# A change to a kernel

A Trainium2 kernel in raw Bass. Each change is traced through the code before it is run; then its result is given, and at the end why.

## The inputs

From the reference program:

~~~python
D_MODEL = 1024
BATCH = 1
SEQ = 2048
DEPTH = 1
CHUNK = 64
ROPE_THETA = 10000.0
A_HEADS = 8
A_KV_HEADS = 2
A_HEAD_DIM = 64
A_WINDOW = 128
A_WINDOW_CHUNKS = A_WINDOW // CHUNK
B_HEADS = 4
B_HEAD_DIM = 64
B_V_DIM = 2 * B_HEAD_DIM
Q_BLOCK = 128
N_GROUPS = 4
EXPERTS_PER_GROUP = 8
N_EXPERTS = N_GROUPS * EXPERTS_PER_GROUP
TOP_K = 2
EXPERT_FF = 512
ALPHA = (2.0 * DEPTH) ** 0.25
BETA = (8.0 * DEPTH) ** -0.25
LN_EPS = 1e-5
RMS_EPS = 1e-5
NEG_INF = -1e30
A_Q_W = A_HEADS * A_HEAD_DIM
A_KV_W = A_KV_HEADS * A_HEAD_DIM
B_QK_W = B_HEADS * 2 * B_HEAD_DIM
B_V_W = B_HEADS * B_V_DIM
GATE_W = 2 * D_MODEL
IN_SIZES = [A_Q_W, A_KV_W, A_KV_W, B_QK_W, B_QK_W, B_V_W, GATE_W]
IN_W = sum(IN_SIZES)
IN_SPLITS = [int(v) for v in np.cumsum(IN_SIZES[:-1])]
kernel_name = 'hybrid_swa_sink_diffattn_hmoe_deepnorm'
_drawn_inputs = setup_inputs
def setup_inputs(seed: int = 0) -> dict:
    key = jax.random.key(seed)
    ks = jax.random.split(key, 24)
    L, D = DEPTH, D_MODEL
    f32 = jnp.float32
    nrm = lambda k, shape, std: (jax.random.normal(k, shape, f32) * std)
    x = jax.random.normal(ks[0], (BATCH, SEQ, D), f32)
    offs = jax.random.randint(ks[1], (BATCH, 1), 0, 1024, dtype=jnp.int32)
    positions = (jnp.arange(SEQ, dtype=jnp.int32)[None, :] + offs).astype(jnp.int32)
    return {
        'x': x,
        'positions': positions,
        'w_in': nrm(ks[2], (L, D, IN_W), D ** -0.5),
        'b_gate': nrm(ks[3], (L, GATE_W), 0.02),
        'sinks': nrm(ks[4], (L, A_HEADS), 0.5),
        'lambda_q1': nrm(ks[5], (L, B_HEAD_DIM), 0.1),
        'lambda_k1': nrm(ks[6], (L, B_HEAD_DIM), 0.1),
        'lambda_q2': nrm(ks[7], (L, B_HEAD_DIM), 0.1),
        'lambda_k2': nrm(ks[8], (L, B_HEAD_DIM), 0.1),
        'subln_g': 1.0 + nrm(ks[9], (L, B_V_DIM), 0.02),
        'w_proj_a': nrm(ks[10], (L, A_Q_W, D), BETA * A_Q_W ** -0.5),
        'w_proj_b': nrm(ks[11], (L, B_V_W, D), BETA * B_V_W ** -0.5),
        'w_out': nrm(ks[12], (L, D, D), BETA * D ** -0.5),
        'ln1_g': 1.0 + nrm(ks[13], (L, D), 0.02),
        'ln1_b': nrm(ks[14], (L, D), 0.02),
        'w_group': nrm(ks[15], (L, D, N_GROUPS), D ** -0.5),
        'b_group': nrm(ks[16], (L, N_GROUPS), 0.01),
        'w_router': nrm(ks[17], (L, D, N_EXPERTS), D ** -0.5),
        'b_router': nrm(ks[18], (L, N_EXPERTS), 0.01),
        'w_gate_up': nrm(ks[19], (L, N_EXPERTS, D, 2 * EXPERT_FF), D ** -0.5),
        'w_down': nrm(ks[20], (L, N_EXPERTS, EXPERT_FF, D), BETA * EXPERT_FF ** -0.5),
        'ln2_g': 1.0 + nrm(ks[21], (L, D), 0.02),
        'ln2_b': nrm(ks[22], (L, D), 0.02),
    }
def setup_inputs(seed=0):
    import zlib
    import numpy as np
    out = dict(_drawn_inputs(seed))
    spreads = {}
    factors = {'b_gate': 8.0,
     'sinks': 200.0,
     'lambda_q1': 176.275,
     'lambda_k1': 3.495,
     'lambda_q2': 4.37,
     'lambda_k2': 5.533,
     'subln_g': 20.618,
     'b_group': 22.554,
     'b_router': 15.597,
     'ln2_g': 20.683,
     'ln2_b': 21.381,
     'w_proj_a': 4.61}
    for name, (base, spread) in spreads.items():
        noise = np.random.default_rng([zlib.crc32(name.encode()), seed]).standard_normal(out[name].shape)
        drawn = base * np.exp(spread * noise) if base else spread * noise
        out[name] = __import__('jax').numpy.asarray(drawn.astype(out[name].dtype))
    for name, factor in factors.items():
        out[name] = (out[name] * factor).astype(out[name].dtype)
    return out
~~~

## The kernel

This version passes the check below. Parts that the changes do not touch are left out, as marked.

~~~python
import math
from contextlib import ExitStack
import numpy as np
import concourse.bass as bass
from concourse import mybir
from concourse.alu_op_type import AluOpType as ALU
F32 = mybir.dt.float32
F32R = mybir.dt.float32r
I32 = mybir.dt.int32
ACT = mybir.ActivationFunctionType
AX = mybir.AxisListType
P = 128
SEQ = 2048
D = 1024
KD = D // P
NT = SEQ // P
# ... lines 17 to 21 left out
B_HEADS = 4
BV = 128
# ... lines 24 to 27 left out
ALPHA = 2.0 ** 0.25
EPS = 1e-5
# ... lines 30 to 36 left out
QKV = A_Q + 2 * A_K + 2 * B_QK + B_V
GATE = 2 * D
BANK = 512
# ... lines 40 to 42 left out
VW = A_K + B_V
MAXT = (2 * SEQ) // P + NE - 1
class Phase:
# ... lines 46 to 51 left out
        done = self.ctx.__exit__(*a)
# ... lines 53 to 56 left out
    def sb(self, name, shape, dt=F32):
        return self.ctx.enter_context(self.nc.sbuf_tensor(f"{self.name}_{name}", shape, dt))
    def ps(self, name, shape, dt=F32):
        return self.ctx.enter_context(self.nc.psum_tensor(f"{self.name}_{name}", shape, dt))
    def sem(self, name):
        self.used.append(self.nc.alloc_semaphore(f"{self.name}_{name}"))
        return self.used[-1]
    def sems(self, name, n):
        return [self.sem(f"{name}{i}") for i in range(n)]
    def block(self):
        return self.ctx.enter_context(self.nc.Block())
def settled(eng, passed):
    eng.sem_inc(passed, 1)
def f(ap):
    return ap.bitcast(F32)
# ... lines 72 to 74 left out
        block = ph.block()
        @block.gpsimd
        def _(pool):
            nc.gpsimd.memset(ident[:], 0.0).then_inc(zeroed, 1)
            pool.wait_ge(zeroed, 1)
            nc.gpsimd.affine_select(out=ident[:], in_=ident[:], compare_op=ALU.not_equal, fill=1.0, base=0,
                                    pattern=[[-1, P]], channel_multiplier=1).then_inc(made, 1)
            pool.wait_ge(made, 1)
def prepare_phase(nc, w_in, positions, inv_freq, w_hi, w_lo, cos_t, sin_t, nsin_t):
    NB = 4
# ... lines 85 to 91 left out
        raw = ph.sb("raw", [P, NB, QKV])
        pos_i = ph.sb("pos_i", [P, NT], I32)
        pos_f = ph.sb("pos_f", [P, NT])
        inv = ph.sb("inv", [P, HALF])
# ... lines 96 to 99 left out
        w_loaded, w_his, w_los = ph.sems("w_loaded", NB), ph.sem("w_his"), ph.sems("w_los", NB)
        tables_in, table_step, angles, tables = ph.sem("tables_in"), ph.sem("table_step"), ph.sems("angles", 2), ph.sem("tables")
        tmp = ph.sb("tmp", [P, NT, HALF])
        block = ph.block()
# ... lines 104 to 107 left out
        def _(pool):
            for k in POOL_LOW:
                low(pool, nc.gpsimd, k)
        @block.sync
        def _(sp):
            with nc.allow_non_contiguous_dma("one position a partition"):
                sp.dma_start(pos_i[:], positions.rearrange("b (t p) -> p (b t)", p=P)).then_inc(tables_in, 16)
            sp.dma_start(inv[:], inv_freq.to_broadcast([P, HALF])).then_inc(tables_in, 16)
            for k in range(KD):
                if k >= NB:
                    sp.wait_ge(w_los[k % NB], k // NB)
                sp.dma_start(raw[:, k % NB, :], w_in[0, k * P:(k + 1) * P, 0:QKV]).then_inc(w_loaded[k % NB], 16)
        @block.scalar
        def _(act):
            for k in range(KD):
                act.wait_ge(w_loaded[k % NB], 16 * (k // NB + 1))
                nc.scalar.activation(w_hi[:, k, 0:QKV], raw[:, k % NB, :], ACT.Copy).then_inc(w_his, 1)
            for n, (table, reduced) in enumerate(((sin_t, red), (cos_t, turns))):
                act.wait_ge(angles[n], 1)
                nc.scalar.activation(table[:], reduced[:], ACT.Sin).then_inc(tables, 1)
            act.wait_ge(tables, 2)
            nc.scalar.activation(nsin_t[:], sin_t[:], ACT.Copy, scale=-1.0).then_inc(tables, 1)
            act.wait_ge(tables, 3)
# ... lines 131 to 164 left out
def project_phase(nc, x, w_hi, w_lo, cos_t, sin_t, nsin_t, ident, xt_hi, xt_lo, qk_hi, qk_lo, v_hi, v_lo):
    HX = D // 2
    with Phase(nc, "j") as ph:
        x_in = ph.sb("x_in", [P, 2, D])
        xh = ph.sb("xh", [P, 2, D], F32R)
        xl = ph.sb("xl", [P, 2, D], F32R)
        by_cos = ph.sb("by_cos", [P, 2, BANK])
        by_sin = ph.sb("by_sin", [P, 2, BANK])
        turned = ph.sb("turned", [P, 2, BANK])
# ... lines 174 to 177 left out
        pg = [ph.ps(f"pg{j}", [P, BANK]) for j in range(5)]
        pt = [ph.ps(f"pt{j}", [P, BANK]) for j in range(2)]
        px = ph.ps("px", [P, HX])
        x_loaded = ph.sems("x_loaded", 2)
        x_turned, x_hi, x_lo, x_stored = ph.sem("x_turned"), ph.sem("x_hi"), ph.sem("x_lo"), ph.sems("x_stored", 2)
        product = ph.sems("product", 5)
        v_hi_done, v_lo_done = ph.sem("v_hi_done"), ph.sem("v_lo_done")
        scaled, rotated = ph.sem("scaled"), ph.sem("rotated")
        transposed, qk_hi_done, qk_lo_done = ph.sem("transposed"), ph.sem("qk_hi_done"), ph.sem("qk_lo_done")
        stored = ph.sem("stored")
        block = ph.block()
        ROT = [j for j, g in enumerate(GROUPS) if g[1]]
        VOFF = {1: 0, 4: A_K}
        @block.sync
        def _(sp):
            def load(t, u):
                sp.dma_start(x_in[:, u, :], x[0, bass.ts(t, P), :]).then_inc(x_loaded[u], 16)
# ... lines 195 to 269 left out
        def _(pool):
            pool.sem_inc(rotated, 2)
            with pool.Fori(0, NT) as t:
                for r in range(4):
                    n, w = 4 * t + r, GROUPS[ROT[r]][1]
                    pool.wait_ge(scaled, n + 5)
                    pool.wait_ge(transposed, n + 1)
                    nc.gpsimd.tensor_tensor(turned[:, r % 2, 0:w], by_cos[:, r % 2, 0:w], by_sin[:, r % 2, 0:w],
                                            ALU.add).then_inc(rotated, 1)
# ... lines 279 to 320 left out
        def _(dve):
# ... lines 322 to 374 left out
                low(3)
# ... lines 376 to 474 stand in the diff
    GH = A_HEADS // A_KV
    assert A_KV == 2
    UNITS = A_KV * NT
    with Phase(nc, "a") as ph:
# ... lines 479 to 488 left out
        parts = ph.sb("parts", [P, A_KV, GH, 2, HD])
        o = ph.sb("o", [P, 2, A_KV, GH, HD])
        sink = ph.sb("sink", [P, A_KV, GH])
        mx, m, nb, se, den, inv, sums, diff = (ph.sb(n, [P, A_KV, GH]) for n in
                                               ("mx", "m", "nb", "se", "den", "inv", "sums", "diff"))
        raw = ph.sb("raw", [P, 2, D])
        mask_f = ph.sb("mask_f", [P, P + 2 * W])
        mask = ph.sb("mask", [P, P + 2 * W], F32R)
        bank = [ph.ps(f"s{g}", [P, GH // 2, BANK]) for g in range(A_KV)]
        tp = ph.ps("tp", [CHUNK, GH, P])
        tc = ph.ps("tc", [P, GH, P])
        po = [ph.ps(f"o{g}", [P, GH, 2, HD]) for g in range(A_KV)]
# ... lines 501 to 503 left out
        turned, t_hi, t_lo, pv, scaled = (ph.sem(n) for n in ("turned", "t_hi", "t_lo", "pv", "scaled"))
        added, stored = ph.sem("added"), ph.sems("stored", 2)
        w_in, w_his, w_los = ph.sems("w_in", 2), ph.sem("w_his"), ph.sem("w_los")
        block = ph.block()
# ... lines 508 to 569 left out
            def low_w(n):
                pool.wait_ge(w_his, n + 1)
                nc.gpsimd.tensor_tensor(w_lo[:, n, :], raw[:, n % 2, :], f(w_hi[:, n, :]), ALU.subtract).then_inc(w_los, 1)
# ... lines 573 to 661 left out
        def _(dve):
# ... lines 663 to 683 left out
            def unit(n, k, u, g, n0, tail):
# ... lines 685 to 694 left out
                if not n0:
                    dve.wait_ge(summed, 2 * n)
                    if g:
                        scale(n - 1, k, u, 0)
                    else:
                        scale(n - 1, k - (1 - u), 1 - u, 1)
            maxima(0, 0)
            maxima(1, 1)
# ... lines 703 to 709 stand in the diff
    AHEAD = 3
    groups = [(i * P + P + BANK - 1) // BANK for i in range(NQ)]
    before = [sum(groups[:i]) for i in range(NQ + 1)]
    GB = before[NQ]
    SB = MAPS * GB
    def keys(i, g):
        return slice(g * BANK, min((g + 1) * BANK, (i + 1) * P))
    steps = [(i, g) for i in range(NQ) for g in range(groups[i])]
    first_step = before[:NQ]
    scores_at, exps_at, combine_at = [[] for _ in steps], [[] for _ in steps], [[] for _ in steps]
    for n, (i, g) in enumerate(steps):
        if i + AHEAD < NQ:
            scores_at[n] += [(i + AHEAD, g)] + ([(i + AHEAD, g + 1)] if g + 1 == groups[i] < groups[i + AHEAD] else [])
        if i:
            combine_at[max(n - 2, first_step[i - 1])].append((i, g))
# ... lines 725 to 739 stand in the diff
        mall = ph.sb("mall", [P, AHEAD + 1, MAPS])
        nb = ph.sb("nb", [P, AHEAD + 1, MAPS])
        sums = ph.sb("sums", [P, AHEAD + 1, MAPS])
        inv = ph.sb("inv", [P, AHEAD + 1, MAPS])
        coef = ph.sb("coef", [P, AHEAD + 1])
# ... lines 745 to 749 left out
        mask_f = ph.sb("mask_f", [P, 2, P])
# ... lines 751 to 757 stand in the diff
        pv, scaled, added, stored = ph.sem("pv"), ph.sem("scaled"), ph.sem("added"), ph.sems("stored", 2)
        lam_loaded, lam_step, lam_ready, mask_step = ph.sem("lam_loaded"), ph.sem("lam_step"), ph.sem("lam_ready"), ph.sem("mask_step")
        maxed, inverted, coefed = ph.sem("maxed"), ph.sem("inverted"), ph.sem("coefed")
        block = ph.block()
        @block.sync
        def _(sp):
            for n, lam in enumerate(lambdas):
                sp.dma_start(lam_in[:, n, :], lam.to_broadcast([P, HD])).then_inc(lam_loaded, 16)
            with sp.Fori(0, B_HEADS) as h:
                sp.wait_ge(scores, SB * h + 1)
                for c in range(NCH):
                    cols = slice(c * BANK, (c + 1) * BANK)
                    def part(src, piece):
                        return src[bass.ds(h + piece, 1), :, cols].rearrange("a (m p) n -> p (a m) n", m=MAPS)
                    for half, q_src in ((0, qk_hi), (1, qk_lo)):
                        at_ = slice(half * HD, (half + 1) * HD)
# ... lines 774 to 785 stand in the diff
            pool.wait_ge(mask_step, 1)
            nc.gpsimd.memset(mask_f[0:1, 0, 0:CHUNK], 1.0).then_inc(mask_step, 1)
            nc.gpsimd.memset(mask_f[0:1, 1, CHUNK:P], NEG).then_inc(mask_step, 1)
            with pool.Fori(0, B_HEADS) as h:
                for i in range(NQ):
                    pool.wait_ge(scaled, NQ * h + i + 3)
                    if i >= 2:
                        pool.wait_ge(stored[i % 2], 16 * (NQ // 2 * h + i // 2))
                    nc.gpsimd.tensor_tensor(o[:, i % 2, :], parts[:, i % 2, 0, :], parts[:, i % 2, 1, :], ALU.add).then_inc(added, 1)
                    pool.wait_ge(added, NQ * h + i + 1)
                    pool.dma_start(ob[i * P:(i + 1) * P, bass.ds(h * BV, BV)], o[:, i % 2, :]).then_inc(stored[i % 2], 16)
                for u in range(2):
                    pool.wait_ge(stored[u], 16 * (NQ // 2) * (h + 1))
        @block.tensor
# ... lines 800 to 805 stand in the diff
                diag = ks.stop == (i + 1) * P
# ... lines 807 to 818 left out
            def turn(h, i, g):
                n = before[i] + g
                pe.wait_ge(combined, GB * h + n + 1)
# ... lines 822 to 843 stand in the diff
                for i in range(AHEAD):
                    for g in range(groups[i]):
                        scores_of(h, i, g)
                turn(h, 0, 0)
# ... lines 848 to 855 stand in the diff
            act.wait_ge(lam_step, 2)
            nc.scalar.activation(lam_exp[:], lam_sum[:], ACT.Exp).then_inc(lam_ready, 1)
            def exps(h, i, m):
                u, L = i % (AHEAD + 1), (i + 1) * P
                act.wait_ge(biased, NQ * h + i + 1)
                nc.scalar.activation(sc[:, u, m, 0:L], sc[:, u, m, 0:L], ACT.Exp, bias=nb[:, u, m:m + 1],
                                     scale=SCALE, accum_out=sums[:, u, m:m + 1]).then_inc(exped, 1)
# ... lines 863 to 893 stand in the diff
            nc.vector.tensor_tensor(lam_prod[:], lam_in[:, 0:4:2, :], lam_in[:, 1:4:2, :], ALU.mult).then_inc(lam_step, 1)
# ... lines 895 to 897 left out
            nc.vector.tensor_tensor(neg_lam[:], lam_exp[:, 1:2], lam_exp[:, 0:1], ALU.subtract).then_inc(lam_step, 1)
# ... lines 899 to 917 left out
            def invert(h, i):
# ... lines 919 to 922 left out
                nc.vector.reciprocal(inv[:, u, :], sums[:, u, :]).then_inc(inverted, 1)
            def weigh(h, i):
                u, k = i % (AHEAD + 1), NQ * h + i
                dve.wait_ge(inverted, k + 1)
                nc.vector.scalar_tensor_tensor(coef[:, u:u + 1], inv[:, u, 1:2], neg_lam[:], sums[:, u, 0:1],
# ... lines 928 to 942 stand in the diff
                        copies(h, i, g)
                    maximum(h, i)
                    bias(h, i)
                invert(h, 0)
                weigh(h, 0)
                combine(h, 0, 0)
# ... lines 949 to 955 stand in the diff
                        invert(h, j)
                    for j in copied_blocks:
                        bias(h, j)
# ... lines 959 to 962 left out
# ... lines 963 to 968 stand in the diff
        gt = ph.sb("gt", [P, 2, GATE])
        xin = ph.sb("xin", [P, 2, D])
# ... lines 971 to 973 left out
        pa = ph.sb("pa", [P, D])
        pb = ph.sb("pb", [P, D])
        y = ph.sb("y", [P, 2, D])
# ... lines 977 to 983 stand in the diff
        sd, rs = ph.sb("sd", [P, 1]), ph.sb("rs", [P, 1])
        pt = ph.ps("pt", [P, D])
        psa, psb, psw = ph.ps("psa", [P, D]), ph.ps("psb", [P, D]), ph.ps("psw", [P, D])
        passed = ph.sem("passed")
        vec_in, vec_step = ph.sem("vec_in"), ph.sem("vec_step")
# ... lines 989 to 993 left out
        gated_a, gated_b, mixed, y_done = (ph.sem(n) for n in ("gated_a", "gated_b", "mixed", "y_done"))
        var_done, sd_done, centred, affine = (ph.sem(n) for n in ("var_done", "sd_done", "centred", "affine"))
        out_step, stored = ph.sem("out_step"), ph.sems("stored", 2)
        block = ph.block()
# ... lines 998 to 1017 left out
            def load_x(t, u):
                sp.dma_start(xin[:, u, :], x[0, bass.ts(t, P), :]).then_inc(xin_in[u], 16)
# ... lines 1020 to 1035 left out
        def _(pe):
# ... lines 1037 to 1048 left out
            def step(t, k, u):
# ... lines 1050 to 1066 left out
                if is_tile(t - 1):
                    if is_tile(t - 2):
                        pe.wait_ge(y_done, t - 1)
                    product(psw, mh, ml, range(KD), KA + KB, w_done)
            pe.wait_ge(normed, 1)
            turn(oin[:, 0, :], ab_turned)
# ... lines 1073 to 1079 stand in the diff
                act.wait_ge(squared, t + 1)
                nc.scalar.activation(rt[:], ss[:], ACT.Sqrt, bias=eps[:], scale=1.0 / BV).then_inc(rooted, 1)
# ... lines 1082 to 1084 left out
            def step(t, k, u):
                if is_tile(t - 1):
                    act.wait_ge(m_turned, t)
                    nc.scalar.activation(mh[:], pt[:], ACT.Copy).then_inc(m_hi, 1)
                if is_tile(t + 1):
# ... lines 1090 to 1096 stand in the diff
                    act.wait_ge(affine, t - 1)
                    act.dma_start(x1[bass.ts(t - 2, P), :], y[:, u, :]).then_inc(stored[u], 16)
# ... lines 1099 to 1101 left out
            for u in range(2):
                act.wait_ge(stored[u], 16 * (NT // 2 + 1))
# ... lines 1104 to 1109 stand in the diff
                    pool.wait_ge(centred, t - 1)
                    nc.gpsimd.tensor_tensor(y[:, u, :], y[:, u, :], gam[:], ALU.mult).then_inc(out_step, 1)
                    pool.wait_ge(out_step, t - 1)
                    nc.gpsimd.tensor_tensor(y[:, u, :], y[:, u, :], bet[:], ALU.add).then_inc(affine, 1)
                if is_tile(t):
                    pool.wait_ge(gated_b, t + 1)
                    nc.gpsimd.tensor_tensor(pa[:], pa[:], pb[:], ALU.add).then_inc(mixed, 1)
            over_steps(pool, step)
        @block.vector
# ... lines 1119 to 1125 stand in the diff
                b = oin[:, u, A_Q:]
                dve.wait_ge(oin_in[u], 32 * (k + 1))
                nc.vector.tensor_tensor(pb[:, 0:B_V], b, b, ALU.mult).then_inc(rms_step, 1)
# ... lines 1129 to 1136 left out
            def low_ab(t):
                dve.wait_ge(ab_hi, t + 1)
                nc.vector.tensor_tensor(abl[:], pt[:], f(abh[:]), ALU.subtract).then_inc(ab_lo, 1)
            def norm(t, k, u):
# ... lines 1141 to 1147 stand in the diff
                dve.wait_ge(norm_step, 2 * t + 1)
                settled(dve, passed)
                nc.vector.bn_aggr(mv[:], st[:]).then_inc(var_done, 1)
                dve.wait_ge(sd_done, t + 1)
# ... lines 1152 to 1154 left out
            def step(t, k, u):
# ... lines 1156 to 1161 left out
                    norm(t - 2, k - 1, u)
# ... lines 1163 to 1171 stand in the diff
            low_ab(0)
            over_steps(dve, step)
def route_phase(nc, ident, x1, w_group, b_group, w_router, b_router, slots, wts, bounds, slot_token, raw, load_raw):
    NL = NG + NE
    B = BANK // P
    NBATCH = NT // B
    with Phase(nc, "r") as ph:
        xin = ph.sb("xin", [P, B, D])
        th = ph.sb("th", [P, 2, KD, B * P], F32R)
        tl = ph.sb("tl", [P, 2, KD, B * P], F32R)
# ... lines 1182 to 1192 left out
        gm, km, z, pg, m1, m2, e2, rr = (ph.sb(n, [P, NT, 1]) for n in ("gm", "km", "z", "pg", "m1", "m2", "e2", "rr"))
        gk, gsel, gexp = (ph.sb(n, [P, NT, NG]) for n in ("gk", "gsel", "gexp"))
        el, ek, sel1, sel2, el2 = (ph.sb(n, [P, NT, EPG]) for n in ("el", "ek", "sel1", "sel2", "el2"))
        o1, o2, both, wide = (ph.sb(n, [P, NT, NG, EPG]) for n in ("o1", "o2", "both", "wide"))
        before = ph.sb("before", [P, NT + 1, NE])
        place = ph.sb("place", [P, NT, NE])
# ... lines 1199 to 1202 left out
        pt = ph.ps("pt", [P, 2, D])
# ... lines 1204 to 1208 left out
        loaded, w_loaded, consts, split = ph.sems("loaded", B), ph.sem("w_loaded"), ph.sem("consts"), ph.sem("split")
        turned, t_hi, t_lo, product, logits = (ph.sem(n) for n in ("turned", "t_hi", "t_lo", "product", "logits"))
        chain, exp_in, exp_out, counted, zeroed, scattered = (ph.sem(n) for n in ("chain", "exp_in", "exp_out", "counted", "zeroed", "scattered"))
        placed, raw_in = ph.sem("placed"), ph.sem("raw_in")
        block = ph.block()
        @block.sync
        def _(sp):
            with nc.allow_non_contiguous_dma("short rows of the router's weights"):
                sp.dma_start(wr[:, :, 0:NG], w_group[0].rearrange("(k p) n -> p k n", p=P)).then_inc(w_loaded, 16)
                sp.dma_start(wr[:, :, NG:], w_router[0].rearrange("(k p) n -> p k n", p=P)).then_inc(w_loaded, 16)
            sp.dma_start(br[:, 0:NG], b_group.to_broadcast([P, NG])).then_inc(w_loaded, 16)
            sp.dma_start(br[:, NG:], b_router.to_broadcast([P, NE])).then_inc(w_loaded, 16)
            sp.wait_ge(consts, 7)
            sp.dma_start(slot_token.rearrange("(t p) n -> t (p n)", p=P), zero[:]).then_inc(zeroed, 16)
            with sp.Fori(0, NBATCH) as i:
                for u in range(B):
                    sp.wait_ge(turned, B * i + u + 1)
                    sp.dma_start(xin[:, u, :], x1[bass.ts(B * i + u, P), :]).then_inc(loaded[u], 16)
            for n in range(raw.shape[1]):
                load_raw(sp, raw, 0, n).then_inc(raw_in, 16)
            sp.wait_ge(raw_in, 16 * raw.shape[1])
# ... lines 1230 to 1392 left out
def expert_phase(nc, ident, x1, slot_token, bounds, raw, load_raw, ys):
    EARLY = 4
# ... lines 1395 to 1399 left out
    HP = FF // PIECES
    HX = D // 2
# ... lines 1402 to 1405 left out
        xh = ph.sb("xh", [P, D], F32R)
        xl = ph.sb("xl", [P, D], F32R)
# ... lines 1408 to 1417 left out
        py, px = ph.ps("py", [P, D]), ph.ps("px", [P, HX])
        phh = [ph.ps(f"phh{p}", [P, BANK]) for p in range(PIECES)]
        passed = ph.sem("passed")
        tab_in, tab_turned, tab_done = ph.sem("tab_in"), ph.sem("tab_turned"), ph.sem("tab_done")
        raw_in = ph.sems("raw_in", NS)
        w_hi, w_lo, w_lo_pool = ph.sem("w_hi"), ph.sem("w_lo"), ph.sem("w_lo_pool")
# ... lines 1424 to 1426 left out
        down_done, y_out, stored = ph.sem("down_done"), ph.sem("y_out"), ph.sem("stored")
        zeroed, rest = ph.sem("zeroed"), ph.sem("rest")
        block = ph.block()
# ... lines 1430 to 1450 left out
        def _(sp):
            sp.dma_start(tab[:], slot_token.rearrange("(t p) n -> t (p n)", p=P)).then_inc(tab_in, 16)
            sp.wait_ge(zeroed, 1)
            n = all_tiles(sp)
            with sp.Fori(0, n) as _g:
                sp.sem_inc(rest, 16)
            with sp.Fori(n, MAXT + 1) as g:
                sp.dma_start(ys[bass.ts(g, P), :], zero[:]).then_inc(rest, 16)
            with sp.Fori(0, NE - 1) as e:
                for s in range(NS):
                    wait_low(sp, e, s)
                    load_raw(sp, raw, e + 1, s).then_inc(raw_in[s], 16)
            sp.wait_ge(rest, (MAXT + 1) * 16)
# ... lines 1464 to 1662 left out
def combine_phase(nc, x1, ys, slots, wts, ln_g, ln_b, out):
    NB = 4
    with Phase(nc, "o") as ph:
        xin, y1, y2, z = (ph.sb(n, [P, NB, D]) for n in ("xin", "y1", "y2", "z"))
# ... lines 1667 to 1669 left out
        st, mv = ph.sb("st", [P, NB, 2, 6]), ph.sb("mv", [P, NB, 2])
        sd, rs, shift = (ph.sb(n, [P, NB]) for n in ("sd", "rs", "shift"))
        eps = ph.sb("eps", [P, 1])
        passed = ph.sem("passed")
        vec_in, eps_set, loaded = ph.sem("vec_in"), ph.sem("eps_set"), ph.sems("loaded", NB)
        picked, got = ph.sem("picked"), ph.sems("got", NB)
        scaled, weighed, first_in, summed, counted = (ph.sem(n) for n in ("scaled", "weighed", "first_in", "summed", "counted"))
        var_done, sd_done, inverted, shifted, normed, times, finished = (
            ph.sem(n) for n in ("var_done", "sd_done", "inverted", "shifted", "normed", "times", "finished"))
        stored = ph.sems("stored", NB)
        block = ph.block()
# ... lines 1681 to 1691 left out
        def _(sp):
            for src, dst in ((ln_g, gam), (ln_b, bet)):
                sp.dma_start(dst[:], src.to_broadcast([P, D])).then_inc(vec_in, 16)
            for b in range(NB):
                sp.sem_inc(stored[b], 16)
            def step(t, of):
                if of(0):
                    b, k = of(0)
                    if of(NB):
                        sp.wait_ge(scaled, t - NB + 1)
                    sp.dma_start(xin[:, b, :], x1[bass.ts(t, P), :]).then_inc(loaded[b], 16)
                if of(4):
                    b, k = of(4)
                    sp.wait_ge(finished, t - 3)
                    sp.dma_start(out[0, bass.ts(t - 4, P), :], z[:, b, :]).then_inc(stored[b], 16)
            over_steps(sp, step)
            for b in range(NB):
                sp.wait_ge(stored[b], 16 * (NT // NB + 1))
# ... lines 1710 to 1785 left out
def program(nc, a, out, phases=99):
    def dram(name, shape):
        return nc.dram_tensor(name, shape, F32, kind="Internal").ap()
    xt_hi, xt_lo = dram("xt_hi", (NT, P, D)), dram("xt_lo", (NT, P, D))
    qk_hi, qk_lo = dram("qk_hi", (NPIECE, P, SEQ)), dram("qk_lo", (NPIECE, P, SEQ))
    v_hi, v_lo = dram("v_hi", (NT, P, VW)), dram("v_lo", (NT, P, VW))
    gates = dram("gates", (SEQ, GATE))
    with ExitStack() as ctx:
        ident = ctx.enter_context(nc.sbuf_tensor("ident", [P, P], F32))
        constants_phase(nc, ident, None)
        with Phase(nc, "qkv") as ph:
            w_hi = ph.sb("w_hi", [P, KD, QKV], F32R)
            w_lo = ph.sb("w_lo", [P, KD, QKV], F32R)
# ... lines 1799 to 1807 stand in the diff
        with Phase(nc, "mw") as ph:
            w_hi = ph.sb("w_hi", [P, len(w_slices), D], F32R)
            w_lo = ph.sb("w_lo", [P, len(w_slices), D], F32R)
            window_attention_phase(nc, a["sinks"], ident, qk_hi, qk_lo, v_hi, v_lo, oa, w_slices, w_hi, w_lo)
# ... lines 1812 to 1821 left out
            raw = ph.sb("raw", [P, KD + FF // P, D])
# ... lines 1823 to 1844 left out
~~~

## The check

Each version is built for the chip and then run in the instruction-level simulator with its race detector on. The run must end, and the outputs must be finite and agree with the reference within bounds. A version can fail by a data race, a semaphore race, a deadlock, NaN or inf, wrong values, a read of memory that it has not written, or a refusal by the build. The simulator fills memory that was never written with NaN and refuses most reads of bytes that still belong to an earlier tile.

## Change 1, to the kernel above

~~~diff
--- before.py
+++ after.py
@@ -376,99 +376,6 @@
             low_x(0, 0, 0)
             low_x(0, 0, 1)
             over_tiles(dve, tile)
-def gates_phase(nc, w_in, b_gate, xt_hi, xt_lo, gates):
-    with Phase(nc, "g") as ph:
-        raw = ph.sb("raw", [P, 2, GATE])
-        w_hi = ph.sb("w_hi", [P, KD, GATE], F32R)
-        w_lo = ph.sb("w_lo", [P, KD, GATE], F32R)
-        xh = ph.sb("xh", [P, 2, D], F32R)
-        xl = ph.sb("xl", [P, 2, D], F32R)
-        bias = ph.sb("bias", [P, GATE])
-        out = ph.sb("out", [P, GATE])
-        pg = [ph.ps(f"pg{j}", [P, BANK]) for j in range(8)]
-        w_loaded, w_his, w_los = ph.sems("w_loaded", 2), ph.sem("w_his"), ph.sem("w_los")
-        x_loaded, b_loaded = ph.sems("x_loaded", 2), ph.sem("b_loaded")
-        product, biased, gated, stored = ph.sem("product"), ph.sem("biased"), ph.sem("gated"), ph.sem("stored")
-        block = ph.block()
-        NG4 = GATE // BANK
-        @block.sync
-        def _(sp):
-            def load(t, u):
-                sp.dma_start(f(xh[:, u, :]), xt_hi[bass.ds(t, 1)]).then_inc(x_loaded[u], 16)
-                sp.dma_start(f(xl[:, u, :]), xt_lo[bass.ds(t, 1)]).then_inc(x_loaded[u], 16)
-            for u in range(2):
-                load(u, u)
-            with sp.Fori(0, KD // 2) as i:
-                for w in range(2):
-                    k = 2 * i + w
-                    sp.wait_ge(w_los, k + 1)
-                    sp.dma_start(raw[:, w, :], w_in[0, bass.ts(k, P), QKV:QKV + GATE]).then_inc(w_loaded[w], 16)
-            sp.dma_start(bias[:], b_gate.to_broadcast([P, GATE])).then_inc(b_loaded, 16)
-            with sp.Fori(1, NT // 2) as i:
-                for u in range(2):
-                    t = 2 * i + u
-                    sp.wait_ge(product, NG4 * (t - 1))
-                    load(t, u)
-        @block.tensor
-        def _(pe):
-            for u in range(2):
-                pe.wait_ge(x_loaded[u], 32)
-            for k in range(KD):
-                pe.wait_ge(w_los, 3 + k)
-                ks = slice(k * P, (k + 1) * P)
-                for u in range(2):
-                    for j in range(NG4):
-                        cs, bank = slice(j * BANK, (j + 1) * BANK), pg[4 * u + j]
-                        nc.tensor.matmul(bank[:], xh[:, u, ks], w_hi[:, k, cs], start=(k == 0), stop=False)
-                        nc.tensor.matmul(bank[:], xl[:, u, ks], w_hi[:, k, cs], start=False, stop=False)
-                        last = nc.tensor.matmul(bank[:], xh[:, u, ks], w_lo[:, k, cs], start=False, stop=(k == KD - 1))
-                        if k == KD - 1:
-                            last.then_inc(product, 1)
-            with pe.Fori(1, NT // 2) as i:
-                for u in range(2):
-                    t = 2 * i + u
-                    pe.wait_ge(x_loaded[u], 32 * (i + 1))
-                    for j in range(NG4):
-                        pe.wait_ge(biased, NG4 * t + j + 1)
-                        bank = pg[4 * u + j]
-                        for k in range(KD):
-                            ks, cs = slice(k * P, (k + 1) * P), slice(j * BANK, (j + 1) * BANK)
-                            nc.tensor.matmul(bank[:], xh[:, u, ks], w_hi[:, k, cs], start=(k == 0), stop=False)
-                            nc.tensor.matmul(bank[:], xl[:, u, ks], w_hi[:, k, cs], start=False, stop=False)
-                            last = nc.tensor.matmul(bank[:], xh[:, u, ks], w_lo[:, k, cs], start=False, stop=(k == KD - 1))
-                        last.then_inc(product, 1)
-        @block.vector
-        def _(dve):
-            dve.sem_inc(w_los, 2)
-            dve.sem_inc(biased, 2 * NG4)
-            with dve.Fori(0, KD) as k:
-                dve.wait_ge(w_his, k + 1)
-                nc.vector.tensor_tensor(w_lo[:, bass.ds(k, 1), :], raw[:, bass.ds(k % 2, 1), :],
-                                        f(w_hi[:, bass.ds(k, 1), :]), ALU.subtract).then_inc(w_los, 1)
-            dve.wait_ge(b_loaded, 16)
-            with dve.Fori(0, NT // 2) as i:
-                for u in range(2):
-                    for j in range(NG4):
-                        t = 2 * i + u
-                        dve.wait_ge(product, NG4 * t + j + 1)
-                        if j == 0:
-                            dve.wait_ge(stored, 16 * (t + 1))
-                        at = slice(j * BANK, (j + 1) * BANK)
-                        nc.vector.tensor_tensor(out[:, at], pg[4 * u + j][:], bias[:, at], ALU.add).then_inc(biased, 1)
-        @block.scalar
-        def _(act):
-            act.sem_inc(stored, 16)
-            with act.Fori(0, KD // 2) as i:
-                for w in range(2):
-                    k = 2 * i + w
-                    act.wait_ge(w_loaded[w], 16 * (i + 1))
-                    nc.scalar.activation(w_hi[:, bass.ds(k, 1), :], raw[:, w:w + 1, :], ACT.Copy).then_inc(w_his, 1)
-            with act.Fori(0, NT) as t:
-                act.wait_ge(biased, NG4 * t + 3 * NG4)
-                nc.scalar.activation(out[:], out[:], ACT.Sigmoid).then_inc(gated, 1)
-                act.wait_ge(gated, t + 1)
-                act.dma_start(gates[bass.ts(t, P), :], out[:]).then_inc(stored, 16)
-            act.wait_ge(stored, 16 * (NT + 1))
 def window_attention_phase(nc, sinks, ident, qk_hi, qk_lo, v_hi, v_lo, oa, w_slices, w_hi, w_lo):
     assert len(w_slices) == NT
     W = CHUNK + P
@@ -703,7 +610,7 @@
             over_tiles(dve, unit)
             dve.wait_ge(summed, 2 * UNITS)
             scale(UNITS - 1, NT // 2 - 1, 1, 1)
-def diff_attention_phase(nc, lambdas, ident, qk_hi, qk_lo, v_hi, v_lo, ob):
+def diff_attention_phase(nc, w_in, b_gate, xt_hi, xt_lo, gates, lambdas, ident, qk_hi, qk_lo, v_hi, v_lo, ob):
     MAPS = 2
     NQ = SEQ // P
     NCH = SEQ // BANK
@@ -725,15 +632,33 @@
     for i in range(1, NQ):
         exps_at[max(first_step[i - 1] - 1, 0)].append((i, 0))
         exps_at[first_step[i - 1]].append((i, 1))
+    FIRST = 4
+    load = [0] * FIRST + [2 * P + keys(*steps[n]).stop - keys(*steps[n]).start for n in range(FIRST, GB)]
+    done = [sum(load[:n]) for n in range(GB + 1)]
+    unit_of = [min(NT * (2 * done[n] + load[n]) // (2 * done[GB]), NT - 1) if n >= FIRST else None for n in range(GB)]
+    assert [u for n, u in enumerate(unit_of) if n >= FIRST and u != unit_of[n - 1]] == list(range(NT))
+    PASSES = 3 * KD
+    slots_of = [[(n, half) for n in range(GB) for half in range(2) if unit_of[n] == u] for u in range(NT)]
+    gate_at = {}
+    for u in range(NT):
+        for q, place in enumerate(slots_of[u]):
+            gate_at[place] = range(PASSES * q // len(slots_of[u]), PASSES * (q + 1) // len(slots_of[u]))
+    ended_at = [[u for u in range(NT) if slots_of[u][-1][0] == n] for n in range(GB)]
+    SPLIT = 2
     with Phase(nc, "b") as ph:
         qs = ph.sb("qs", [P, MAPS, SEQ], F32R)
         kh = ph.sb("kh", [P, MAPS, SEQ], F32R)
         kl = ph.sb("kl", [P, MAPS, SEQ], F32R)
         vhl = ph.sb("vhl", [P, NT, 2, BV], F32R)
         sc = ph.sb("sc", [P, AHEAD + 1, MAPS, SEQ])
-        at = ph.sb("at", [P, SEQ])
-        th = ph.sb("th", [P, SEQ], F32R)
-        tl = ph.sb("tl", [P, SEQ], F32R)
+        at = ph.sb("at", [P, 2, BANK])
+        th = ph.sb("th", [P, 2, BANK], F32R)
+        tl = ph.sb("tl", [P, 2, BANK], F32R)
+        g_raw = ph.sb("g_raw", [P, 2, BANK])
+        g_wh, g_wl = ph.sb("g_wh", [P, KD, BANK], F32R), ph.sb("g_wl", [P, KD, BANK], F32R)
+        g_xh, g_xl = ph.sb("g_xh", [P, 2, D], F32R), ph.sb("g_xl", [P, 2, D], F32R)
+        g_bias = ph.sb("g_bias", [P, BANK])
+        g_out = ph.sb("g_out", [P, 2, BANK])
         parts = ph.sb("parts", [P, 2, 2, BV])
         o = ph.sb("o", [P, 2, BV])
         mx = ph.sb("mx", [P, AHEAD + 1, MAPS, NCH])
@@ -751,7 +676,11 @@
         mask = ph.sb("mask", [P, 2, P], F32R)
         bank = [ph.ps(f"s{j}", [P, BANK]) for j in range(4)]
         pt = [ph.ps(f"t{j}", [P, BANK]) for j in range(2)]
-        po = [ph.ps(f"o{j}", [P, 2 * BV]) for j in range(2)]
+        po = ph.ps("po", [P, 2 * BV])
+        pg = ph.ps("pg", [P, BANK])
+        g_raw_in, g_x_in, g_bias_in, g_stored = ph.sems("g_raw_in", 2), ph.sems("g_x_in", 2), ph.sem("g_bias_in"), ph.sems("g_stored", 2)
+        passed = ph.sem("passed")
+        g_w_hi, g_w_lo, g_product, g_biased, g_done = (ph.sem(n) for n in ("g_w_hi", "g_w_lo", "g_product", "g_biased", "g_done"))
         qk_loaded, v_loaded = ph.sems("qk_loaded", NCH), ph.sems("v_loaded", NCH)
         scores, copied, biased, exped = ph.sem("scores"), ph.sem("copied"), ph.sem("biased"), ph.sem("exped")
         combined, turned, t_hi, t_lo = ph.sem("combined"), ph.sem("turned"), ph.sem("t_hi"), ph.sem("t_lo")
@@ -774,12 +703,31 @@
                         sp.dma_start(f(qs[at_, :, cols]), part(q_src, 5)).then_inc(qk_loaded[c], 16)
                         sp.dma_start(f(kh[at_, :, cols]), part(qk_hi, 9)).then_inc(qk_loaded[c], 16)
                         sp.dma_start(f(kl[at_, :, cols]), part(qk_lo, 9)).then_inc(qk_loaded[c], 16)
+                w_col, b_col = sp.snap(h * BANK + QKV), sp.snap(h * BANK)
+                def load_w(k):
+                    sp.wait_ge(g_w_lo, KD * h + k + 1)
+                    sp.dma_start(g_raw[:, k % 2, :], w_in[0, k * P:(k + 1) * P, bass.ds(w_col, BANK)]).then_inc(g_raw_in[k % 2], 16)
+                def load_x(t):
+                    sp.wait_ge(g_product, NT * h + t + 1)
+                    sp.dma_start(f(g_xh[:, t % 2, :]), xt_hi[t]).then_inc(g_x_in[t % 2], 16)
+                    sp.dma_start(f(g_xl[:, t % 2, :]), xt_lo[t]).then_inc(g_x_in[t % 2], 16)
+                load_w(0)
+                load_w(1)
+                load_x(0)
                 sp.wait_ge(pv, NQ * h + 1)
                 for c in range(NCH):
                     ts = slice(4 * c, 4 * c + 4)
                     vc = bass.ds(h * BV + A_K, BV)
                     sp.dma_start(f(vhl[:, ts, 0, :]), v_hi[ts, :, vc].rearrange("t p n -> p t n")).then_inc(v_loaded[c], 16)
                     sp.dma_start(f(vhl[:, ts, 1, :]), v_lo[ts, :, vc].rearrange("t p n -> p t n")).then_inc(v_loaded[c], 16)
+                load_x(1)
+                sp.wait_ge(g_biased, NT * h + 1)
+                settled(sp, passed)
+                sp.dma_start(g_bias[:], b_gate[:, bass.ds(b_col, BANK)].to_broadcast([P, BANK])).then_inc(g_bias_in, 16)
+                for k in range(2, KD):
+                    load_w(k)
+                for t in range(2, NT):
+                    load_x(t)
         @block.gpsimd
         def _(pool):
             nc.gpsimd.memset(mask_f[:], 0.0).then_inc(mask_step, 1)
@@ -800,6 +748,7 @@
         def _(pe):
             pe.sem_inc(scores, 1)
             pe.sem_inc(pv, 1)
+            pe.sem_inc(g_product, 2)
             pe.wait_ge(mask_step, 4)
             def scores_of(h, i, g):
                 ks = keys(i, g)
@@ -822,22 +771,37 @@
                 pe.wait_ge(t_lo, GB * h + n + 1)
                 ks = keys(i, g)
                 for c in range(ks.start, ks.stop, P):
-                    last = nc.tensor.transpose(pt[n % 2][:, c - ks.start:c - ks.start + P], at[:, c:c + P], ident[:])
+                    last = nc.tensor.transpose(pt[n % 2][:, c - ks.start:c - ks.start + P], at[:, n % 2, c - ks.start:c - ks.start + P], ident[:])
                 last.then_inc(turned, 1)
+            def gate(h, n, half):
+                u = unit_of[n]
+                for q in gate_at.get((n, half), ()):
+                    k, part = q // 3, q % 3
+                    if q == 0:
+                        pe.wait_ge(g_x_in[u % 2], 32 * (NT // 2 * h + u // 2 + 1))
+                        pe.wait_ge(g_biased, NT * h + u + 1)
+                    if u == 0 and part == 0:
+                        pe.wait_ge(g_w_lo, KD * h + k + 3)
+                    ks = slice(k * P, (k + 1) * P)
+                    x_side, w_side = (g_xl if part == 1 else g_xh)[:, u % 2, ks], (g_wl if part == 2 else g_wh)[:, k, :]
+                    last = nc.tensor.matmul(pg[:], x_side, w_side, start=(q == 0), stop=(q == PASSES - 1))
+                    if q == PASSES - 1:
+                        last.then_inc(g_product, 1)
             def values_of(h, i, g):
-                pe.wait_ge(t_lo, GB * h + before[i] + g + 3)
+                n = before[i] + g
+                pe.wait_ge(t_lo, GB * h + n + 3)
                 ks = keys(i, g)
                 if g == 0:
-                    pe.wait_ge(scaled, NQ * h + i + 1)
+                    pe.wait_ge(scaled, NQ * h + i + 2)
                 if i % 4 == 0 and ks.stop == (i + 1) * P:
                     pe.wait_ge(v_loaded[g], 32 * (h + 1))
                 for c in range(ks.start, ks.stop, P):
-                    b, bs = c // P, slice(c, c + P)
+                    b, bs = c // P, slice(c - ks.start, c - ks.start + P)
                     if b:
-                        nc.tensor.matmul(po[i % 2][:, 0:BV], tl[:, bs], vhl[:, b, 0, :], start=False, stop=False)
-                    last = nc.tensor.matmul(po[i % 2][:], th[:, bs], vhl[:, b].rearrange("p s d -> p (s d)"), start=(b == 0), stop=(0 < b == i))
+                        nc.tensor.matmul(po[:, 0:BV], tl[:, n % 2, bs], vhl[:, b, 0, :], start=False, stop=False)
+                    last = nc.tensor.matmul(po[:], th[:, n % 2, bs], vhl[:, b].rearrange("p s d -> p (s d)"), start=(b == 0), stop=(0 < b == i))
                     if not b:
-                        last = nc.tensor.matmul(po[i % 2][:, 0:BV], tl[:, bs], vhl[:, b, 0, :], start=False, stop=(b == i))
+                        last = nc.tensor.matmul(po[:, 0:BV], tl[:, n % 2, bs], vhl[:, b, 0, :], start=False, stop=(b == i))
                 if ks.stop == (i + 1) * P:
                     last.then_inc(pv, 1)
             with pe.Fori(0, B_HEADS) as h:
@@ -848,8 +812,10 @@
                 for n, (i, g) in enumerate(steps):
                     for made in scores_at[n]:
                         scores_of(h, *made)
+                    gate(h, n, 0)
                     if n + 1 < GB:
                         turn(h, *steps[n + 1])
+                    gate(h, n, 1)
                     values_of(h, i, g)
         @block.scalar
         def _(act):
@@ -863,31 +829,50 @@
             def high(h, i, g):
                 n, ks = before[i] + g, keys(i, g)
                 act.wait_ge(turned, GB * h + n + 1)
-                if i and groups[i - 1] == 1 and g == 0:
-                    act.wait_ge(pv, NQ * h + i + 1)
-                nc.scalar.activation(th[:, ks], pt[n % 2][:, 0:ks.stop - ks.start], ACT.Copy).then_inc(t_hi, 1)
+                nc.scalar.activation(th[:, n % 2, 0:ks.stop - ks.start], pt[n % 2][:, 0:ks.stop - ks.start], ACT.Copy).then_inc(t_hi, 1)
             def finish(h, i):
                 act.wait_ge(inverted, NQ * h + i + 1)
                 act.wait_ge(pv, NQ * h + i + 2)
                 if i >= 2:
                     act.wait_ge(added, NQ * h + i - 1)
-                nc.scalar.activation(parts[:, i % 2].rearrange("p s d -> p (s d)"), po[i % 2][:], ACT.Copy, scale=inv[:, i % (AHEAD + 1), 0:1]).then_inc(scaled, 1)
+                nc.scalar.activation(parts[:, i % 2].rearrange("p s d -> p (s d)"), po[:], ACT.Copy, scale=inv[:, i % (AHEAD + 1), 0:1]).then_inc(scaled, 1)
+            def high_w(h, k):
+                if k == 0:
+                    act.wait_ge(g_product, NT * h + 2)
+                act.wait_ge(g_raw_in[k % 2], 16 * (KD // 2 * h + k // 2 + 1))
+                nc.scalar.activation(g_wh[:, k, :], g_raw[:, k % 2, :], ACT.Copy).then_inc(g_w_hi, 1)
+            def gate_out(h, u):
+                act.wait_ge(g_biased, NT * h + u + 2)
+                nc.scalar.activation(g_out[:, u % 2, :], g_out[:, u % 2, :], ACT.Tanh, scale=0.5).then_inc(g_done, 1)
+                act.wait_ge(g_done, NT * h + u + 1)
+                act.dma_start(gates[u * P:(u + 1) * P, bass.ds(h * BANK, BANK)], g_out[:, u % 2, :]).then_inc(g_stored[u % 2], 16)
             act.wait_ge(lam_step, 4)
+            for u in range(2):
+                act.sem_inc(g_stored[u], 16)
             with act.Fori(0, B_HEADS) as h:
                 for m in range(MAPS):
                     exps(h, 0, m)
                 for n, (i, g) in enumerate(steps):
                     high(h, i, g)
+                    if i and g == 0:
+                        finish(h, i - 1)
+                    for k in range(SPLIT * n, min(SPLIT * n + SPLIT, KD)):
+                        high_w(h, k)
                     for taken in exps_at[n]:
                         exps(h, *taken)
-                    if i and g == 0:
-                        finish(h, i - 1)
+                    for u in ended_at[n - 1] if n else ():
+                        gate_out(h, u)
                 finish(h, NQ - 1)
+                gate_out(h, NT - 1)
                 act.wait_ge(added, NQ * (h + 1))
+            for u in range(2):
+                act.wait_ge(g_stored[u], 16 * (NT // 2 * B_HEADS + 1))
         @block.vector
         def _(dve):
             dve.sem_inc(copied, 4)
             dve.sem_inc(t_lo, 2)
+            dve.sem_inc(g_w_lo, 2)
+            dve.sem_inc(g_biased, 1)
             dve.wait_ge(mask_step, 3)
             nc.vector.tensor_copy(mask[:], mask_f[:]).then_inc(mask_step, 1)
             dve.wait_ge(lam_loaded, 64)
@@ -928,15 +913,25 @@
                                                ALU.mult, ALU.mult).then_inc(coefed, 1)
                 dve.wait_ge(coefed, k + 1)
             def combine(h, i, g):
-                u, ks = i % (AHEAD + 1), keys(i, g)
-                if i and g < groups[i - 1]:
-                    dve.wait_ge(turned, GB * h + before[i - 1] + g + 1)
-                nc.vector.scalar_tensor_tensor(at[:, ks], sc[:, u, 1, ks], coef[:, u:u + 1], sc[:, u, 0, ks],
+                u, ks, n = i % (AHEAD + 1), keys(i, g), before[i] + g
+                if n >= 2:
+                    dve.wait_ge(turned, GB * h + n - 1)
+                nc.vector.scalar_tensor_tensor(at[:, n % 2, 0:ks.stop - ks.start], sc[:, u, 1, ks], coef[:, u:u + 1], sc[:, u, 0, ks],
                                                ALU.mult, ALU.add).then_inc(combined, 1)
             def low(h, i, g):
                 n, ks = before[i] + g, keys(i, g)
                 dve.wait_ge(t_hi, GB * h + n + 1)
-                nc.vector.tensor_tensor(tl[:, ks], pt[n % 2][:, 0:ks.stop - ks.start], f(th[:, ks]), ALU.subtract).then_inc(t_lo, 1)
+                nc.vector.tensor_tensor(tl[:, n % 2, 0:ks.stop - ks.start], pt[n % 2][:, 0:ks.stop - ks.start],
+                                        f(th[:, n % 2, 0:ks.stop - ks.start]), ALU.subtract).then_inc(t_lo, 1)
+            def low_w(h, k):
+                dve.wait_ge(g_w_hi, KD * h + k + 1)
+                nc.vector.tensor_tensor(g_wl[:, k, :], g_raw[:, k % 2, :], f(g_wh[:, k, :]), ALU.subtract).then_inc(g_w_lo, 1)
+            def gate_bias(h, u):
+                if u == 0:
+                    dve.wait_ge(g_bias_in, 16 * (h + 1))
+                dve.wait_ge(g_product, NT * h + u + 3)
+                dve.wait_ge(g_stored[u % 2], 16 * (NT // 2 * h + u // 2 + 1))
+                nc.vector.tensor_tensor(g_out[:, u % 2, :], pg[:], g_bias[:], ALU.add).then_inc(g_biased, 1)
             with dve.Fori(0, B_HEADS) as h:
                 for i in range(AHEAD):
                     for g in range(groups[i]):
@@ -949,7 +944,11 @@
                 copied_blocks = []
                 for n, (i, g) in enumerate(steps):
                     begun = [j for j, c in combine_at[n] if c == 0]
+                    for u in ended_at[n - 1] if n else ():
+                        gate_bias(h, u)
                     low(h, i, g)
+                    for k in range(SPLIT * n, min(SPLIT * n + SPLIT, KD)):
+                        low_w(h, k)
                     for j in copied_blocks:
                         maximum(h, j)
                     for j in begun:
@@ -963,6 +962,7 @@
                     for made in scores_at[n]:
                         copies(h, *made)
                     copied_blocks = [j for j, c in scores_at[n] if c == groups[j] - 1]
+                gate_bias(h, NT - 1)
 def merge_phase(nc, ident, w_hi, w_lo, oa, ob, gates, x, subln_g, ln_g, ln_b, x1):
     KA, KB = A_Q // P, B_V // P
     with Phase(nc, "m") as ph:
@@ -977,7 +977,7 @@
         gam = ph.sb("gam", [P, D])
         bet = ph.sb("bet", [P, D])
         sg = ph.sb("sg", [P, BV])
-        eps = ph.sb("eps", [P, 1])
+        eps, eps_x = ph.sb("eps", [P, 1]), ph.sb("eps_x", [P, 1])
         ss, rt, ri = (ph.sb(n, [P, B_HEADS]) for n in ("ss", "rt", "ri"))
         st = ph.sb("st", [P, 2, 6])
         mv = ph.sb("mv", [P, 2])
@@ -1073,7 +1073,7 @@
             over_steps(pe, step)
         @block.scalar
         def _(act):
-            act.wait_ge(vec_step, 2)
+            act.wait_ge(vec_step, 3)
             for u in range(2):
                 act.sem_inc(stored[u], 16)
             def root(t):
@@ -1090,7 +1090,7 @@
                     root(t + 1)
                 if is_tile(t - 2):
                     act.wait_ge(var_done, t - 1)
-                    nc.scalar.activation(sd[:], mv[:, 1:2], ACT.Sqrt, bias=eps[:]).then_inc(sd_done, 1)
+                    nc.scalar.activation(sd[:], mv[:, 1:2], ACT.Sqrt, bias=eps_x[:]).then_inc(sd_done, 1)
                 if is_tile(t + 1):
                     high_ab(t + 1)
                 if is_tile(t - 2):
@@ -1104,6 +1104,7 @@
         @block.gpsimd
         def _(pool):
             nc.gpsimd.memset(eps[:], EPS).then_inc(vec_step, 1)
+            nc.gpsimd.memset(eps_x[:], EPS / (ALPHA * ALPHA)).then_inc(vec_step, 1)
             pool.wait_ge(vec_in, 48)
             def step(t, k, u):
                 if is_tile(t - 2):
@@ -1119,7 +1120,7 @@
         def _(dve):
             dve.wait_ge(vec_in, 48)
             nc.vector.tensor_scalar(sg[:], sg[:], 1.0 - LAM_INIT, None, ALU.mult).then_inc(vec_step, 1)
-            dve.wait_ge(vec_step, 2)
+            dve.wait_ge(vec_step, 3)
             def heads(ap):
                 return ap.rearrange("p (h d) -> p h d", h=B_HEADS)
             def rms(t, k, u):
@@ -1141,7 +1142,7 @@
                 dve.wait_ge(w_done, t + 1)
                 dve.wait_ge(xin_in[u], 16 * (k + 1))
                 dve.wait_ge(stored[u], 16 * (k + 1))
-                nc.vector.scalar_tensor_tensor(y[:, u, :], xin[:, u, :], ALPHA, psw[:], ALU.mult, ALU.add).then_inc(y_done, 1)
+                nc.vector.scalar_tensor_tensor(y[:, u, :], psw[:], 0.5 / ALPHA, xin[:, u, :], ALU.mult, ALU.add).then_inc(y_done, 1)
                 dve.wait_ge(y_done, t + 1)
                 nc.vector.bn_stats(st[:, 0, :], y[:, u, 0:BANK])
                 nc.vector.bn_stats(st[:, 1, :], y[:, u, BANK:]).then_inc(norm_step, 1)
@@ -1163,9 +1164,9 @@
                 if is_tile(t):
                     dve.wait_ge(a_done, t + 1)
                     dve.wait_ge(gt_in[u], 16 * (k + 1))
-                    nc.vector.tensor_tensor(pa[:], psa[:], gt[:, u, 0:D], ALU.mult).then_inc(gated_a, 1)
+                    nc.vector.scalar_tensor_tensor(pa[:], gt[:, u, 0:D], 1.0, psa[:], ALU.add, ALU.mult).then_inc(gated_a, 1)
                     dve.wait_ge(b_done, t + 1)
-                    nc.vector.tensor_tensor(pb[:], psb[:], gt[:, u, D:], ALU.mult).then_inc(gated_b, 1)
+                    nc.vector.scalar_tensor_tensor(pb[:], gt[:, u, D:], 1.0, psb[:], ALU.add, ALU.mult).then_inc(gated_b, 1)
                 if is_tile(t + 1):
                     low_ab(t + 1)
             rms(0, 0, 0)
@@ -1799,9 +1800,8 @@
             cos_t, sin_t, nsin_t = (ph.sb(n, [P, NT, HALF]) for n in ("cos", "sin", "nsin"))
             prepare_phase(nc, a["w_in"], a["positions"], a["inv_freq"], w_hi, w_lo, cos_t, sin_t, nsin_t)
             project_phase(nc, a["x"], w_hi, w_lo, cos_t, sin_t, nsin_t, ident, xt_hi, xt_lo, qk_hi, qk_lo, v_hi, v_lo)
-        gates_phase(nc, a["w_in"], a["b_gate"], xt_hi, xt_lo, gates)
         ob = dram("ob", (SEQ, B_V))
-        diff_attention_phase(nc, [a["lambda_q1"], a["lambda_k1"], a["lambda_q2"], a["lambda_k2"]], ident, qk_hi, qk_lo, v_hi, v_lo, ob)
+        diff_attention_phase(nc, a["w_in"], a["b_gate"], xt_hi, xt_lo, gates, [a["lambda_q1"], a["lambda_k1"], a["lambda_q2"], a["lambda_k2"]], ident, qk_hi, qk_lo, v_hi, v_lo, ob)
         oa = dram("oa", (SEQ, A_Q))
         x1 = dram("x1", (SEQ, D))
         w_slices = [(a[w], k) for w in ("w_proj_a", "w_proj_b", "w_out") for k in range(a[w].shape[1] // P)]
~~~

### Trace

1. Hunks in order.
- `gates_phase` goes, with its semaphores and the `Sigmoid`.
- The diff phase takes the gate operands; new tables `unit_of`, `slots_of`, `gate_at`, `ended_at`.
- `at`, `th`, `tl` shrink to `[P, 2, BANK]`; new `g_*` buffers.
- `po` becomes one tile, `pg` is new; new `g_*` semaphores and `passed`.
- sp: `load_w`, `load_x`, bias load.
- pe: `g_product` preset 2, `gate`, slots `n % 2`, wait `scaled ... + 2`.
- act: `high` loses its `pv` wait; `finish` moves up; `high_w`, `gate_out`.
- dve: presets `g_w_lo` 2, `g_biased` 1; new `combine` wait; `low_w`, `gate_bias`.
- Merge: `eps_x`, `vec_step` 3, tanh algebra. `program` drops one call.

2. Tables. `groups` is 1, 2, 3, 4, four times each, so GB = 40, even, and parity holds across heads. Loads from step 4 sum to 17408 − 1280 + 36·256 = 25344, 1584 a unit. Midpoints of steps 4 to 11: 384, 960, 1536, 2176, 2816, 3520, 4224, 4992. Unit 0 is steps 4–6, unit 1 steps 7–8, unit 2 steps 9–10, unit 3 starts at 11. A load is at most 768, so no unit is skipped; step 39 has midpoint 24960, unit 15. The assert holds. At most about four steps give eight slots for 24 passes, so no range is empty. `ended_at[39]` is served by the tail calls.

3. Space. PSUM: 4 + 2 + 1 + 1 = 8 banks. SBUF a partition: `qs`, `kh`, `kl` 49152, `vhl` 16384, `sc` 65536, `at`/`th`/`tl` 12288, `g_raw` 4096, `g_wh`/`g_wl` 32768, `g_xh`/`g_xl` 16384, `g_bias` 2048, `g_out` 4096: 202752. Adding `parts` 2048, `o` 1024, masks 2048, `lam_in` 1024, `lam_prod` 512, `ident` 512 and about 300 of small tiles gives about 210200. The Trainium skill (SBUF — State Buffer) leaves about 208 KiB. The margin is about 2700; lines 745–749 are left out, so the `lam_*` sizes come from their uses.

4. `at` slots. Can `combine(n)` overwrite a slot under its transpose? It waits `turned >= GB*h + n - 1`, which is `turn(n-2)` done. For n = 0, 1 of head h > 0, dve has passed `low(39)`, behind `high(39)` and `turn(39)`. Is the earlier issue a deadlock? Block i+1's `combine(g)` sits at step max(n−2, `first_step[i]`), after `low` of that step, so never before step n−2, where `turn(n-2)` is already done. The order stays ascending, as the counts need.

5. `th`, `tl` slots. `high(n)` writes slot n%2, last read by `values_of(n-2)` at the end of pe step n−2. `turn(n)` is issued in step n−1, and `high` waits `turned >= n + 1`. The Trainium skill (PSUM — Partial Sum Buffer) states that matmuls start and complete in program order, and a transpose is a matmul. For head h > 0, `turn(h,0,0)` follows `values_of(39)`. `low(n-2)`'s read of `th` is closed by `turn`'s wait `t_lo >= n + 1` (preset 2). The dropped `pv` wait is covered by the same chain.

6. One `po`. `added` for block 0 waits `scaled >= 3`, and the old wait `i + 1` meant `finish(i-2)`; both fit a preset of 2, whose line is left out. Then `i + 2` means `finish(i-1)`; for h = 0, i = 0 it is 2, met by the preset. `finish(i-1)` now follows `high(n)` and needs `pv` from step n−1 and `added` of block i−3. Nothing from pe step n is needed, so no cycle forms.

7. Weights. `load_w(k)` waits `g_w_lo >= 8h + k + 1`: k = 2 needs 3, `low_w(0)`, which follows `high_w(0)`; both readers of the slot are done. k = 0 of head 1 needs 9, `low_w(6)`. `high_w` waits `g_raw_in`: k = 2 gives 32; head 1, k = 0 gives 80, the fifth load. `high_w(h,0)` waits `g_product >= 16h + 2`, all units of the earlier head, guarding `g_wh`; `g_wl` follows through `g_w_hi`. pe waits `8h + k + 3`, `low_w(k)`. The increments come from one engine each.

8. Cycle through sp? Before `load_w(2)` sp waits `scores`, `g_w_lo` (`load_w(0)`: 8h+1, `load_w(1)`: 8h+2), `g_product` (`load_x(0)`: 16h+1, `load_x(1)`: 16h+2), `pv >= 16h + 1`, `g_biased >= 16h + 1`: all earlier-head events, the last being the tail `gate_bias(15)`. act step 0: `high(0)`, `high_w(0)`, `high_w(1)`. dve step 0: `low(0)`, `low_w(0)`, `low_w(1)`. act step 1 needs `load_w(2)`, released by dve step 0; dve's `low_w` at step n needs only act's step n up to `high_w`, which precedes `exps`. sp ends at `load_x(15)`, waiting for unit 13, then starts the next head; act's tail needs nothing from that.

9. x slots. `load_x(t)` waits `16h + t + 1`, unit t−2 done, its slot's reader. pe waits 32·(8h + u//2 + 1): u = 0 gives 32, u = 15 of h = 3 gives 1024, 32 pairs. The next pair on a slot waits for the product, so the count is exact.

10. `pg`. pe at q = 0 waits `g_biased >= 16h + u + 1`, `gate_bias(u-1)`. Unit 0 ends at pe (6, half 1); `gate_bias(0)` heads dve step 7 and waits `g_product >= 3`. pe step 7 starts unit 1 after `scores_of`, whose banks come from copies of earlier dve steps. dve step 6 needs `turn(6)` and step-6 scores, all ahead of that stall. `start=(q == 0)` clears only `pg`'s own bank.

11. `g_out`, `g_bias`. `gate_bias(u)` waits `g_stored >= 16(8h + u//2 + 1)`: u = 0 is met by act's preset 16, u = 2 needs 32, the store of unit 0 issued at act step 7; it runs at dve step 11. `gate_out` waits `u + 2`, `gate_bias(u)`, then `g_done` before the DMA. It closes act step 7 after `exps`, and `gate_bias(0)` precedes `low(7)`. The final wait is 16·33: preset plus 32 stores. A DMA can increment `g_stored[0]` only after act's preset, by act's own order. The bias load waits for all earlier-head reads.

12. Coverage. Four heads × 512 columns from `QKV` cover GATE = 2048; 16 units cover all rows of `gates`. `xt_hi`, `xt_lo` come from `project_phase`.

13. Algebra. sigmoid(z) = (1 + tanh(z/2))/2, so `(gt + 1) * psa` is twice the old value and `psw` doubles. New y = x + psw·0.5/ALPHA is old y / ALPHA, and `eps_x` = EPS/ALPHA² leaves the norm unchanged. Each `scalar_tensor_tensor` has one PSUM input. `vec_step` has three increments and both printed waits are 3; lines 1129–1136 are left out. The Trainium skill (ScalarE: Activation LUTs) puts tanh in the exp set.

14. Weighing. No printed count disagrees, no cycle was found, and space fits narrowly. The riskiest new access is `high`'s write to `th[:, n % 2]` with no `pv` wait, closed by `act.wait_ge(turned, GB * h + n + 1)` through matmul order. Remaining risks are the SBUF margin and the registers of the two `snap` calls. The forecast is a pass.

Verdict before the run: it passes the check (chance of passing: 66 in 100).

### Result

The version passed the check. It also gave the right result on a Trainium2 chip.

## Why change 1 passed

A near version failed with a data race:

~~~text
PsumBankConflict: PSUM bank conflict (core 0): PE WRITE(b_po) and the earlier Activation READ(b_po) both use PSUM bank 6, partitions 0-31, and nothing orders them: the earlier instruction is Activation instruction #218 and engine PE is only synchronized with Activation instructions through #216.
Prior Instruction I-3638 : ACT Activation wait:S[b_pv]>=R[Activation_tmp_3597] out=[dt.float32@b_parts_set:[[512, 128], [1, 256]]] in=[dt.float32@b_po_set:[[512, 128], [1, 256]], 0, dt.float32@b_inv_set:[[8, 128], [1, 1]], 0] func=ActivationFunctionType.Copy  update:S[b_scaled]++1
[cut]
~~~

From that version to this one (the hunks that bear on the fault; 3 others are left out):

~~~diff
--- before.py
+++ after.py
@@ -677,7 +677,8 @@
         bank = [ph.ps(f"s{j}", [P, BANK]) for j in range(4)]
         pt = [ph.ps(f"t{j}", [P, BANK]) for j in range(2)]
-        po = ph.ps("po", [P, 2, 2 * BV])
+        po = ph.ps("po", [P, 2 * BV])
         pg = ph.ps("pg", [P, BANK])
         g_raw_in, g_x_in, g_bias_in, g_stored = ph.sems("g_raw_in", 2), ph.sems("g_x_in", 2), ph.sem("g_bias_in"), ph.sems("g_stored", 2)
+        passed = ph.sem("passed")
         g_w_hi, g_w_lo, g_product, g_biased, g_done = (ph.sem(n) for n in ("g_w_hi", "g_w_lo", "g_product", "g_biased", "g_done"))
         qk_loaded, v_loaded = ph.sems("qk_loaded", NCH), ph.sems("v_loaded", NCH)
@@ -790,5 +793,5 @@
                 ks = keys(i, g)
                 if g == 0:
-                    pe.wait_ge(scaled, NQ * h + i + 1)
+                    pe.wait_ge(scaled, NQ * h + i + 2)
                 if i % 4 == 0 and ks.stop == (i + 1) * P:
                     pe.wait_ge(v_loaded[g], 32 * (h + 1))
@@ -796,8 +799,8 @@
                     b, bs = c // P, slice(c - ks.start, c - ks.start + P)
                     if b:
-                        nc.tensor.matmul(po[:, i % 2, 0:BV], tl[:, n % 2, bs], vhl[:, b, 0, :], start=False, stop=False)
-                    last = nc.tensor.matmul(po[:, i % 2, :], th[:, n % 2, bs], vhl[:, b].rearrange("p s d -> p (s d)"), start=(b == 0), stop=(0 < b == i))
+                        nc.tensor.matmul(po[:, 0:BV], tl[:, n % 2, bs], vhl[:, b, 0, :], start=False, stop=False)
+                    last = nc.tensor.matmul(po[:], th[:, n % 2, bs], vhl[:, b].rearrange("p s d -> p (s d)"), start=(b == 0), stop=(0 < b == i))
                     if not b:
-                        last = nc.tensor.matmul(po[:, i % 2, 0:BV], tl[:, n % 2, bs], vhl[:, b, 0, :], start=False, stop=(b == i))
+                        last = nc.tensor.matmul(po[:, 0:BV], tl[:, n % 2, bs], vhl[:, b, 0, :], start=False, stop=(b == i))
                 if ks.stop == (i + 1) * P:
                     last.then_inc(pv, 1)
@@ -833,5 +836,5 @@
                 if i >= 2:
                     act.wait_ge(added, NQ * h + i - 1)
-                nc.scalar.activation(parts[:, i % 2].rearrange("p s d -> p (s d)"), po[:, i % 2, :], ACT.Copy, scale=inv[:, i % (AHEAD + 1), 0:1]).then_inc(scaled, 1)
+                nc.scalar.activation(parts[:, i % 2].rearrange("p s d -> p (s d)"), po[:], ACT.Copy, scale=inv[:, i % (AHEAD + 1), 0:1]).then_inc(scaled, 1)
             def high_w(h, k):
                 if k == 0:
~~~

The weakest place is `po`. To give `pg` a bank, the two output tiles had to share one. The near version packed them as `[P, 2, 2 * BV]`: two halves of 1024 bytes in one 2 KiB bank. It kept `pe.wait_ge(scaled, NQ * h + i + 1)`, which lets `values_of` for block i start once `finish(h, i - 2)` is done.

`finish(h, i - 1)` could then still be reading the other half. The message names this pair: PE WRITE(b_po) against an Activation READ(b_po) in bank 6, a Copy into `b_parts` that increments `b_scaled`, which is `finish`. The old wait was safe in the earlier kernel because `o0` and `o1` were separate PSUM tensors, likely a bank each.

The deciding rule comes from the Trainium skill (PSUM — Partial Sum Buffer), and the message agrees with it: two engines collide on one bank and quadrant even at different addresses, so PSUM is guarded by bank.

The passing version uses one `[P, 2 * BV]` tile and waits `pe.wait_ge(scaled, NQ * h + i + 2)`. With the preset of 2, which is inferred, that value needs `finish(h, i - 1)`. `finish` itself waits on `pv`, closing the other direction. Moving `finish` up behind `high` likely only shortens TensorE's stall (not run).

The trace in hindsight. The forecast was right. Step 6 decided it: it read `i + 2` as `finish(i-1)`. It treated this as reuse of one tile and never stated the bank rule; step 14 ranked `th` riskiest, not `po`. Step 6 rested on a preset of `scaled` whose line is left out, inferred from the wait `NQ * h + i + 3`. Step 3 estimated the `lam_*` and small tiles from their uses, and step 13 rested on unprinted lines of `rms`. The result settles step 14's two doubts: SBUF fits, and the two `snap` calls build.

To carry over. When two alternating PSUM tiles are merged into one bank on the same partitions, as one tile or as two halves, recount the wait before the next matmul group: it must cover the read of the block just before, not the one two back.
